# A change to a kernel

A Trainium2 kernel in raw Bass for eight cores. Each change is traced through the code before it is run; then its result is given, and at the end why.

## The inputs

From the reference program:

~~~python
D_MODEL = 2048
BATCH = 16
SEQ = 2048
DEPTH = 2
WIDTH_POOL = D_MODEL // 4
WIDTH_CONV = (3 * D_MODEL) // 8
WIDTH_SGU = D_MODEL - WIDTH_POOL - WIDTH_CONV
POOL_WINDOWS = (2, 4, 8, 16)
N_POOL_GROUPS = len(POOL_WINDOWS)
POOL_GROUP_DIM = WIDTH_POOL // N_POOL_GROUPS
CONV_WIDTH = 31
N_SGU_HEADS = 6
SGU_HEAD_DIM = WIDTH_SGU // N_SGU_HEADS
CHUNK = 128
D_FF = 4 * D_MODEL
IN_WIDTH = WIDTH_POOL + 2 * WIDTH_CONV + 2 * WIDTH_SGU
N_MOD = 6
LN_EPS = 1e-5
ALPHA = (2.0 * DEPTH) ** 0.25
BETA = (8.0 * DEPTH) ** -0.25
MOD_INIT = 0.5
kernel_name = 'hybrid_pool_conv_sgu_deepnorm_block'
def setup_inputs(seed: int = 0) -> dict:
    key = jax.random.key(seed)
    ks = jax.random.split(key, 24)
    f32 = jnp.float32
    nrm = lambda k, shape, s: jax.random.normal(k, shape, f32) * s
    L, D = DEPTH, D_MODEL
    return {
        'x': nrm(ks[0], (BATCH, SEQ, D), 1.0),
        'c': nrm(ks[1], (BATCH, D), 1.0),
        'w_mod': nrm(ks[2], (L, D, N_MOD * D), MOD_INIT * D ** -0.5),
        'b_mod': nrm(ks[3], (L, N_MOD * D), 0.02),
        'w_in': nrm(ks[4], (L, D, IN_WIDTH), D ** -0.5),
        'w_pool': nrm(ks[5], (L, N_POOL_GROUPS, POOL_GROUP_DIM, POOL_GROUP_DIM), POOL_GROUP_DIM ** -0.5),
        'ls_pool': 1.0 + nrm(ks[6], (L, WIDTH_POOL), 0.02),
        'conv_w': nrm(ks[7], (L, CONV_WIDTH, WIDTH_CONV), CONV_WIDTH ** -0.5),
        'conv_b': nrm(ks[8], (L, WIDTH_CONV), 0.02),
        'ln_conv_g': 1.0 + nrm(ks[9], (L, WIDTH_CONV), 0.02),
        'ln_conv_b': nrm(ks[10], (L, WIDTH_CONV), 0.02),
        'w_sgu': nrm(ks[11], (L, N_SGU_HEADS, CHUNK, CHUNK), CHUNK ** -0.5),
        'b_sgu': 1.0 + nrm(ks[12], (L, N_SGU_HEADS, CHUNK), 0.02),
        'ln_sgu_g': 1.0 + nrm(ks[13], (L, WIDTH_SGU), 0.02),
        'ln_sgu_b': nrm(ks[14], (L, WIDTH_SGU), 0.02),
        'w_out': nrm(ks[15], (L, D, D), BETA * D ** -0.5),
        'ln_mix_g': 1.0 + nrm(ks[16], (L, D), 0.02),
        'ln_mix_b': nrm(ks[17], (L, D), 0.02),
        'w_ff1': nrm(ks[18], (L, D, D_FF), D ** -0.5),
        'w_ff2': nrm(ks[19], (L, D_FF, D), BETA * D_FF ** -0.5),
        'ln_ff_g': 1.0 + nrm(ks[20], (L, D), 0.02),
        'ln_ff_b': nrm(ks[21], (L, D), 0.02),
    }
~~~

## The kernel

This version passes the check below. Parts that the changes do not touch are left out, as marked.

~~~python
import numpy as np
import concourse.bass as bass
import concourse.mybir as mybir
from concourse.bass_utils import run_bass_kernel_spmd
from contextlib import ExitStack
F32 = mybir.dt.float32
BF16 = mybir.dt.bfloat16
U8 = mybir.dt.uint8
I32 = mybir.dt.int32
F32R = mybir.dt.float32r
AF = mybir.ActivationFunctionType
ALU = mybir.AluOpType
D = 2048
KC = 16
T = 512
L_ALL = 2
# ... lines 17 to 24 left out
ALPHA = (2.0 * L_ALL) ** 0.25
EPS = 1e-5
EPSM = EPS / (ALPHA * ALPHA)
NCORES = 8
NGC = 192
NMU = NGC // 2
U_A, U_GV, U_ZU, U_OUT, U_F1, U_F2 = 0, 2, 8, 11, 19, 51
# ... lines 32 to 39 stand in the diff
        self.h = h
        self.count = 0
class Region:
    _all = {}
    def __init__(self, space, lo, hi, name=""):
        self.space, self.lo, self.hi, self.name = space, lo, hi, name
# ... lines 46 to 60 left out
class K:
# ... lines 62 to 70 left out
    def _waits(self, E, reads, writes):
        deps = {}
        def add(tk):
            s, v = tk
            if deps.get(s, 0) < v:
                deps[s] = v
# ... lines 77 to 93 left out
    def op(self, eng, fn, reads=(), writes=(), inc=True):
        if self.dry:
            return None
        E = self.eng[eng]
        self._waits(E, reads, writes)
        ins = fn()
        v = E.sem.count + 1
        if inc:
            ins.then_inc(E.sem.h, 1)
            E.sem.count += 1
        for R in reads:
            if R.r.get(E.sem, 0) < v:
                R.r[E.sem] = v
        for R in writes:
            R.w = (E.sem, v)
            R.r = {}
        return ins
    def dma(self, q, out, in_, reads, writes, sem, **kw):
        if self.dry:
            return None
        E = self.eng[q]
        self._waits(E, reads, writes)
        ins = E.h.dma_start(out=out, in_=in_, **kw)
        ins.then_inc(sem.h, 16)
        sem.count += 16
        for R in reads:
            R.r[sem] = sem.count
        for R in writes:
            R.w = (sem, sem.count)
            R.r = {}
        return ins
# ... lines 125 to 127 left out
class Buf:
    def __init__(self, arena_ap, lo, nbytes, name):
        self.a, self.lo, self.nbytes, self.name = arena_ap, lo, nbytes, name
        self.reg = Region("sb", lo, lo + nbytes, name)
        self._subs = {}
    def v(self, dt, lo=0, n=None):
        esz = 4 if dt in (F32, I32, F32R) else (2 if dt == BF16 else 1)
        if n is None:
            n = (self.nbytes - lo) // esz
        return self.a[:, self.lo + lo:self.lo + lo + n * esz].bitcast(dt)
    def sub(self, lo, nbytes):
        key = (lo, nbytes)
        if key not in self._subs:
            self._subs[key] = Region("sb", self.lo + lo, self.lo + lo + nbytes, f"{self.name}[{lo}]")
        return self._subs[key]
class Bg:
    def __init__(self, items, s0, s1):
        self.items, self.s0, self.s1, self.done = items, s0, s1, 0
    def pump(self, i):
        want = len(self.items) * (i + 1 - self.s0) / float(self.s1 - self.s0)
        while self.done < len(self.items) and self.done < want:
            self.items[self.done]()
            self.done += 1
    def flush(self):
        while self.done < len(self.items):
            self.items[self.done]()
            self.done += 1
def build_program(npair):
# ... lines 156 to 158 left out
        return nc.dram_tensor(name, shape, dt, kind=kind).ap()
# ... lines 160 to 177 left out
    with es:
        k = K(nc, es)
        ARENA = 225088
        arena = es.enter_context(nc.sbuf_tensor("arena", [128, ARENA], U8))[:, :]
        psum = es.enter_context(nc.psum_tensor("ps", [128, 8 * 512], F32))[:, :]
        banks = [psum[:, i * 512:(i + 1) * 512] for i in range(8)]
        bank_r = [Region("ps", i * 2048, (i + 1) * 2048, f"bank{i}") for i in range(8)]
        SUMB, SQB = 6, 7
        st = {}
# ... lines 187 to 191 left out
        def alloc(name, nbytes):
            lo = (cur[0] + 63) // 64 * 64
            cur[0] = lo + nbytes
            assert cur[0] <= ARENA, (name, cur[0])
# ... lines 196 to 202 stand in the diff
        uo = [U0]
        def ualloc(name, nbytes):
            lo = (uo[0] + 63) // 64 * 64
            uo[0] = lo + nbytes
            assert uo[0] <= U0 + USIZE, (name, uo[0] - U0)
            return Buf(arena, lo, nbytes, name)
        Y = [ualloc("yA", 16384), ualloc("yB", 16384)]
# ... lines 210 to 224 stand in the diff
        WPB = alloc("wpb", 512 * 2)
        CH = alloc("ch", 768 * 4)
# ... lines 227 to 236 stand in the diff
        C2B = alloc("c2b", 64)
        BMD = alloc("bmd", NGC * 4)
        CST = alloc("cst", 16)
# ... lines 240 to 244 left out
        def ppv(nm, l, i0=0, n=1):
            o, per = ppo[nm]
            a = o + l * per + i0
            return PP.v(F32)[:, a:a + n]
        csem = k.newsem("csem")
        NRS = 8
        ringsem = [k.newsem(f"ring{i}") for i in range(NRS)]
        ringsw = [k.newsem(f"ringsw{i}") for i in range(NRS)]
        stsem = [k.newsem(f"wst{i}") for i in range(NRS)]
# ... lines 254 to 260 left out
        cst = CST.v(F32)
        onef, oneb = ONEF.v(F32), ONEB.v(BF16)
        xT = [b_.v(F32).rearrange("p (k t) -> p k t", t=T) for b_ in X]
        hT = [b_.v(BF16).rearrange("p (k t) -> p k t", t=T) for b_ in HT]
        yT = [b_.v(BF16).rearrange("p (k t) -> p k t", t=T) for b_ in Y]
        h1T = [b_.v(BF16).rearrange("p (k t) -> p k t", t=T) for b_ in H1]
        UV = arena[:, U0:U0 + USIZE].bitcast(BF16)
        hg0 = HG[0].lo - U0
        assert HG[1].lo - HG[0].lo == 48 * HW * 2
        hg = UV[:, hg0 // 2:hg0 // 2 + 2 * 48 * HW].rearrange("p (b g t) -> p b g t", b=2, t=HW)
# ... lines 271 to 284 stand in the diff
        bmd = BMD.v(F32)
        def xr(b, kc):
            return X[b].sub(kc * 2048, 2048)
        def hr(b, kc):
            return HT[b].sub(kc * 1024, 1024)
        def yr(b, kc):
            return Y[b].sub(kc * 1024, 1024)
        def h1r(b, j):
            return H1[b].sub(j * 1024, 1024)
        def hgr(b, c):
            return HG[b].sub(c * 8 * HW * 2, 8 * HW * 2)
# ... lines 296 to 302 left out
        def dr(kind, g):
            if (kind, g) not in dreg:
                n = len(dreg)
                dreg[(kind, g)] = Region("dram", n, n + 1, f"{kind}{g}")
            return dreg[(kind, g)]
        order = []
        fetched = {}
# ... lines 310 to 316 stand in the diff
                return g < 3
            if kind == "c":
                return g < NCV
            return g < U_F1
        def ring_fill():
            if k.dry:
                return
            while ring["issued"] < len(order):
                kind, g = order[ring["issued"]]
# ... lines 326 to 329 left out
                lo = min(spots, key=lambda a: ring["last"].get(a, -1))
# ... lines 331 to 335 left out
                buf = ring["bufs"][key]
                rows = slice(g * 128, (g + 1) * 128)
# ... lines 338 to 340 left out
                elif kind == "k":
                    k.dma("sp", buf.v(F32), wk_d[rows, :], [], [buf.reg], ringsem[s])
                else:
                    f_d, b_d = {"w": (wsl_d, wb_d), "z": (wz_d, wzb_d), "c": (wcv_d, wcvb_d)}[kind]
                    cnt = fetched.get((kind, g), 0)
                    fetched[(kind, g)] = cnt + 1
                    need = 1 if late_store(kind, g) else 0
# ... lines 348 to 354 stand in the diff
                ring["bufs"][i] = buf
                ring["issued"] += 1
        def w_get(kind, g):
            if k.dry:
                order.append((kind, g))
                return None
            i = ring["taken"]
            assert order[i] == (kind, g), (order[i], kind, g)
# ... lines 363 to 369 stand in the diff
            ring["live"] = [e for e in ring["live"] if e[0] != w[0]]
            ring_fill()
        def precast(kind, g):
            w = w_get(kind, g)
            w_free(w)
        def mm16(wv, e0, wreg, rhs, rregs, bank, bankr, ks=range(KC)):
# ... lines 376 to 380 left out
        nop = lambda: None
        def setup():
            for buf, src in ((C2, c2_d), (BMD, bmod_d), (PP, pp_d)):
                k.dma("sp", buf.v(F32), src, [], [buf.reg], csem)
# ... lines 385 to 393 left out
            for l in range(L_ALL):
                for m, s1, o0 in ((1, 1.0, ALU.add), (4, 1.0, ALU.add), (2, 1.0 / ALPHA, ALU.mult),
                                  (5, 1.0 / ALPHA, ALU.mult)):
                    v = bmd[:, l * 96 + m * 16:l * 96 + m * 16 + 16]
# ... lines 398 to 409 stand in the diff
            w = w_get("k", l)
            if k.dry:
                return
            r = w[1].reg
# ... lines 414 to 423 stand in the diff
                bank, bankr = nextbank()
                k.op("pe", lambda: nc.tensor.matmul(bank[:, 0:nh * 128], lhsT=onef,
                                                   rhs=wsm[:, h0 * 128:(h0 + nh) * 128],
# ... lines 427 to 433 left out
        def mod_unit(u):
# ... lines 435 to 447 left out
            sc = 1.0 / ALPHA if m in (2, 5) else 1.0
# ... lines 449 to 460 left out
        def x_load(l, b, p, q):
            r0 = (b * npair + p) * 128
            k.dma("sp", X[b].v(F32, q * 8192, 2048), xsrc(l)[r0:r0 + 128, q * 2048:(q + 1) * 2048],
                  xreads(l, b, p, q), [xr(b, q * 4 + j) for j in range(4)], x0sem[b * 4 + q])
        def x_park(l, b, p, q):
            r0 = (b * npair + p) * 128
            dst = y_d if l == L_ALL - 1 else xp_d
            k.dma("act", dst[r0:r0 + 128, q * 2048:(q + 1) * 2048], X[b].v(F32, q * 8192, 2048),
                  [xr(b, q * 4 + j) for j in range(4)],
                  [dr("y" if l == L_ALL - 1 else "xp", (b * npair + p) * 4 + q)], psem[b * 4 + q])
# ... lines 471 to 476 left out
        def hstream_items(l, p):
            seq = [(b, kc) for b in range(2) for kc in range(KC)]
            def ld(i):
                b, kc = seq[i]
                r0 = (b * npair + p) * 128
                k.dma("sp", ft[i % 2][:, 0:T], xsrc(l)[r0:r0 + 128, kc * T:(kc + 1) * T],
                      xreads(l, b, p, kc // 4), [FT[i % 2].reg], xsem[i % 2])
            def use(i):
                b, kc = seq[i]
                h_op(b, l, S1M, SHM, kc, ft[i % 2][:, 0:T], FT[i % 2].reg)
# ... lines 487 to 493 stand in the diff
                     [ONEF.reg, ACC[b].reg], [bank_r[SUMB]])
# ... lines 495 to 513 stand in the diff
                    op0=ALU.mult, op1=ALU.add), [xr(b, kc), bank_r[SUMB]], [xr(b, kc)])
                k.op("dve", lambda: nc.vector.tensor_tensor(
                    out=xT[b][:, kc, :], in0=banks[SQB], in1=xT[b][:, kc, :], op=ALU.mult),
                    [xr(b, kc), bank_r[SQB]], [xr(b, kc)])
            def aff(kc):
                k.op("act", lambda: nc.scalar.activation(
                    out=xT[b][:, kc, :], in_=xT[b][:, kc, :], func=AF.Identity,
                    scale=ppv(gname, l, kc), bias=ppv(bname, l, kc)), [xr(b, kc), PP.reg], [xr(b, kc)])
# ... lines 522 to 528 left out
        def ln_ff_items(b, l, p):
            after = [None] * KC
            for q in range(4):
                after[q * 4 + 3] = lambda q=q: x_park(l, b, p, q)
            return main_ln_items(b, l, "lnfg", "lnfb", after)
# ... lines 534 to 550 left out
        def pair(n):
            l, p = n // npair, n % npair
            first = p == 0
            ticks, att, bgs = [], {}, []
            def at(t, fn):
                att.setdefault(t, []).append(fn)
# ... lines 557 to 566 left out
            def in_chunk(b, unit, half, evict, begin, end):
                def body(w):
                    bank, bankr = nextbank()
                    mm16(w[1].v(BF16), half * 2048, w[1].reg, lambda kc: hT[b][:, kc, :],
                         lambda kc: hr(b, kc), bank, bankr)
                    evict(bank, bankr)
                shared("in", "w", l * NU + unit, begin, end, body)
            def ev_gate(b, c):
                def f(bank, bankr):
                    k.op("act", lambda: nc.scalar.activation(out=ft[b][:, 0:T], in_=bank, func=AF.Sigmoid),
                         [bankr], [FT[b].reg])
                return f
# ... lines 579 to 587 stand in the diff
                          HP[b].v(BF16).rearrange("q (p s) -> q p s", s=64),
                          [HP[b].reg], [dr("hs", b * 6 + c)], hwsem[b])
                return f
            def hg_load(b, c):
                r0 = (b * 6 + c) * 128
                k.dma("sp", hg[:, b, c * 8:c * 8 + 8, HALO:HW],
                      hs_d[r0:r0 + 128, :].rearrange("q (g s) -> q g s", s=64),
                      [dr("hs", b * 6 + c)], [hgr(b, c)], hrsem[b * 6 + c])
            def hg_halo():
# ... lines 597 to 609 stand in the diff
                if k.dry:
                    return
# ... lines 612 to 614 left out
                for gi in range(4):
                    g = u * 4 + gi
                    for d in range(5):
# ... lines 618 to 624 stand in the diff
                k.op("dve", lambda: nc.vector.tensor_tensor(
                    out=CO[i].v(BF16).rearrange("q (g t) -> q g t", t=128),
                    in0=bank.rearrange("q (g t) -> q g t", t=128),
                    in1=ppv("cb", l, u * 4, 4).unsqueeze(2).to_broadcast([128, 4, 128]), op=ALU.add),
                    [bankr, PP.reg], [CO[i].reg])
                k.dma("sp", cs_d[c * 128:(c + 1) * 128, i * 512:(i + 1) * 512], CO[i].v(BF16),
                      [CO[i].reg], [dr("cs", u)], cwsem[i])
            def yc_load(b, c):
                k.dma("sp", yT[b][:, 4 + c, :].rearrange("q (p s) -> q p s", s=64),
# ... lines 634 to 701 stand in the diff
                if k.dry:
                    return
                bank, bankr = nextbank()
                k.op("pe", lambda: nc.tensor.matmul(bank, lhsT=wpb[:, g, :], rhs=yT[b][:, g, :], start=True,
# ... lines 706 to 709 left out
            def vgs(b, tb, i):
# ... lines 711 to 714 left out
                return VGR[b].v(F32), VGR[b].reg
            def zv(b, tb, i):
                def body(w):
                    wv = w[1].v(BF16)
# ... lines 719 to 725 stand in the diff
                    sm = S.v(F32)
                    v, vr = vgs(b, tb, i)
                    k.op("act", lambda: nc.scalar.activation(out=v, in_=bank[:, 0:256], func=AF.Gelu), [bankr], [vr])
                    k.op("dve", lambda: nc.vector.bn_stats(out=sm[:, i * 6:i * 6 + 6], in_=v), [vr, S.reg], [S.reg])
                    if i == 2:
                        SR = [S.reg]
# ... lines 732 to 737 left out
            def zfin(b, tb):
                S = SMALL[b * 4 + tb]
                sm = S.v(F32)
                SR = [S.reg]
# ... lines 742 to 752 stand in the diff
                         [bankr], [yr(b, 10 + h)])
                return f
            def sgu(b, h):
                if k.dry:
                    return
                bank, bankr = nextbank()
                for tb in range(4):
                    k.op("pe", lambda tb=tb: nc.tensor.matmul(
                        bank[:, tb * 128:(tb + 1) * 128], lhsT=vln[b][:, tb, h * 128:(h + 1) * 128],
                        rhs=wmt[:, h, :], start=True, stop=True),
                        [VLN[b].sub(tb * 1536, 1536), WMT.reg], [bankr], inc=(tb == 3))
                k.op("dve", lambda: nc.vector.scalar_tensor_tensor(
                    out=ft[b][:, 0:T].rearrange("p (b t) -> p b t", t=128),
                    in0=bank.rearrange("p (b t) -> p b t", t=128),
# ... lines 767 to 773 stand in the diff
                    bank, bankr = nextbank()
                    mm16(w[1].v(BF16), (oc % 2) * 2048, w[1].reg, lambda kc: yT[b][:, kc, :],
                         lambda kc: yr(b, kc), bank, bankr)
# ... lines 777 to 798 left out
            for c in range(6):
                for half, ev in ((0, ev_gate), (1, ev_val)):
                    for b in range(2):
# ... lines 802 to 813 stand in the diff
                        b, U_A + g // 2, g % 2, ev_a(b, g), g % 2 == 0 and b == 0, g % 2 == 1 and b == 1))
                    at(32 + 2 * g + b, lambda b=b, g=g: pmm(b, g))
            for i in range(3):
                for tb in range(4):
# ... lines 818 to 837 stand in the diff
                        ticks.append(lambda b=b, oc=oc: out_chunk(b, oc, oc % 2 == 0 and b == 0, oc % 2 == 1 and b == 1))
            else:
                for b in range(2):
                    for oc in range(KC):
# ... lines 842 to 870 left out
            else:
                for oc in range(KC):
                    for b in range(2):
                        ticks.append(lambda b=b, oc=oc: ff2(b, oc, 1, b == 0, b == 1))
                bgs.append(Bg(hstream_items((n + 1) // npair, (n + 1) % npair), 260, 290))
# ... lines 876 to 883 stand in the diff
                bgs.append(Bg(mod_items(range(27, 40)), 68, 98))
                bgs.append(Bg(mod_items(range(40, 48)), 108, 158))
                bgs.append(Bg([lambda u=u: precast("w", U_GV + u) for u in range(6)], 198, 258))
# ... lines 887 to 956 left out
        for pi in range(8):
# ... lines 958 to 964 left out
def _prep_shared(inp):
# ... lines 966 to 976 left out
    def pch(a, n):
        return f(a).reshape(L_ALL, n, 128).transpose(2, 0, 1).reshape(128, -1)
    names = dict(lncg="ln_conv_g", lncb="ln_conv_b", lnsg="ln_sgu_g", lnsb="ln_sgu_b", ls="ls_pool",
                 lnmg="ln_mix_g", lnmb="ln_mix_b", lnfg="ln_ff_g", lnfb="ln_ff_b")
# ... lines 981 to 996 stand in the diff
    maps = []
    for r in range(ncores):
# ... lines 999 to 1003 left out
def kernel(**inputs):
    B, S_, D_ = inputs["x"].shape
# ... lines 1006 to 1010 left out
~~~

## The check

Each version is built for the chip and then run in the instruction-level simulator with its race detector on. The run must end, and the outputs must be finite and agree with the reference within bounds. A version can fail by a data race, a semaphore race, a deadlock, NaN or inf, wrong values, a read of memory that it has not written, or a refusal by the build. The simulator fills memory that was never written with NaN and refuses most reads of bytes that still belong to an earlier tile.

## Change 1, to the kernel above

~~~diff
--- before.py
+++ after.py
@@ -32,8 +32,9 @@
 NU = 83
 PPN = (("lncg", 6), ("lncb", 6), ("lnsg", 6), ("lnsb", 6), ("ls", 4),
        ("lnmg", 16), ("lnmb", 16), ("lnfg", 16), ("lnfb", 16), ("cb", 48))
-NPP = L_ALL * sum(n for _, n in PPN)
-HALO = 4
+ROWI = L_ALL * sum(n for _, n in PPN)
+NPP = ROWI + 1
+HALO = 16
 HW = 64 + HALO
 class Sem:
     def __init__(self, h):
@@ -196,7 +197,7 @@
             return Buf(arena, lo, nbytes, name)
         X = [alloc("xA", 32768), alloc("xB", 32768)]
         HT = [alloc("hA", 16384), alloc("hB", 16384)]
-        USIZE = 69632
+        USIZE = 71168
         U0 = (cur[0] + 63) // 64 * 64
         UB = alloc("u", USIZE)
         H1 = [Buf(arena, U0, 32768, "h1A"), Buf(arena, U0 + 32768, 32768, "h1B")]
@@ -210,15 +211,14 @@
         HG = [ualloc("hgA", 48 * HW * 2), ualloc("hgB", 48 * HW * 2)]
         VLN = [ualloc("vlnA", 4 * 768 * 2), ualloc("vlnB", 4 * 768 * 2)]
         VGR = [ualloc(f"vg{i}", 1024) for i in range(2)]
-        AT = [ualloc("aA", 528 * 4), ualloc("aB", 528 * 4)]
+        AT = [ualloc("aA", 576 * 4), ualloc("aB", 576 * 4)]
         HP = [ualloc("hpA", 1024), ualloc("hpB", 1024)]
         CO = [ualloc("co0", 1024), ualloc("co1", 1024)]
         RG = alloc("ring", RING)
         ACC = [alloc("accA", 2048), alloc("accB", 2048)]
         ACQ = [alloc("acqA", 2048), alloc("acqB", 2048)]
         SQ = [alloc(f"sq{i}", 2048) for i in range(2)]
-        TMPA = alloc("tmpa", 2048)
-        FT = [alloc(f"ft{i}", 528 * 4) for i in range(2)]
+        FT = [alloc(f"ft{i}", 576 * 4) for i in range(2)]
         ONEF = alloc("onef", 512)
         ONEB = alloc("oneb", 256)
         WMT = alloc("wmt", 768 * 2)
@@ -227,10 +227,13 @@
         PP = alloc("pp", NPP * 4)
         DER = alloc("der", 6 * L_ALL * 32 * 4)
         INVC = alloc("invc", 256)
-        IOTA = Buf(arena, CO[0].lo, 64, "iota")
-        IOTF = Buf(arena, CO[0].lo + 64, 64, "iotf")
+        IOTA = Buf(arena, CO[0].lo, 512, "iota")
+        IOTF = Buf(arena, CO[1].lo, 512, "iotf")
+        VGP = Buf(arena, VGR[0].lo, 2048, "vgp")
+        HPP = Buf(arena, HP[0].lo, 2048, "hpp")
+        assert VGR[1].lo == VGR[0].lo + 1024 and HP[1].lo == HP[0].lo + 1024
         AHALO = alloc("ahalo", 2 * 64 * 4)
-        HHALO = alloc("hhalo", 2 * 48 * HALO * 2)
+        HHALO = alloc("hhalo", 2 * 48 * 4 * 2)
         SMALL = [alloc(f"small{i}", 128) for i in range(8)]
         SM2 = alloc("sm2", 64)
         C2 = alloc("c2", 128)
@@ -271,14 +274,15 @@
         vln = [b_.v(BF16).rearrange("p (b f) -> p b f", f=768) for b_ in VLN]
         aT = [b_.v(F32) for b_ in AT]
         ft = [b_.v(F32) for b_ in FT]
+        a8s = [v.rearrange("q (p s) -> q p s", s=72) for v in aT]
+        f8s = [v.rearrange("q (p s) -> q p s", s=72) for v in ft]
         sq = [b_.v(F32) for b_ in SQ]
         acc, acq = [b_.v(F32) for b_ in ACC], [b_.v(F32) for b_ in ACQ]
-        tmpa = TMPA.v(F32)
         wmt = WMT.v(BF16).rearrange("p (a t) -> p a t", t=128)
         wpb = WPB.v(BF16).rearrange("p (a t) -> p a t", t=128)
         ch = CH.v(F32).rearrange("p (a t) -> p a t", t=128)
         ahalo = AHALO.v(F32).rearrange("p (b g t) -> p b g t", b=2, t=16)
-        hhalo = HHALO.v(BF16).rearrange("p (b g t) -> p b g t", b=2, t=HALO)
+        hhalo = HHALO.v(BF16).rearrange("p (b g t) -> p b g t", b=2, t=4)
         invc = INVC.v(F32)
         c2b = C2B.v(BF16).rearrange("p (k b) -> p k b", b=2)
         der = DER.v(F32)
@@ -310,7 +314,7 @@
         ring = {}
         usz = {"w": UE * 2, "z": ZE * 2, "c": CE * 2, "m": UE * 2, "k": KE * 4}
         def ring_reset():
-            ring.update(issued=0, taken=0, live=[], bufs={}, last={})
+            ring.update(issued=0, taken=0, live=[], bufs={}, last={}, st={})
             fetched.clear()
         def late_store(kind, g):
             if kind == "z":
@@ -348,7 +352,7 @@
                     if cnt <= need:
                         k.dma("pool", buf.v(BF16), f_d[rows, :], [], [buf.reg], ringsw[s], max_dma_last_dim=8192)
                         if cnt == need:
-                            k.dma("sp", b_d[rows, :], buf.v(BF16), [buf.reg], [dr(kind, g)], stsem[s])
+                            ring["st"][i] = (b_d[rows, :], kind, g, s)
                     else:
                         k.dma("sp", buf.v(BF16), b_d[rows, :], [dr(kind, g)], [buf.reg], ringsem[s])
                 ring["live"].append((i, lo))
@@ -363,7 +367,11 @@
             ring_fill()
             assert ring["issued"] > i
             ring["taken"] += 1
-            return i, ring["bufs"].pop(i)
+            buf = ring["bufs"].pop(i)
+            if i in ring["st"]:
+                out, kind_, g_, s = ring["st"].pop(i)
+                k.dma("sp", out, buf.v(BF16), [buf.reg], [dr(kind_, g_)], stsem[s])
+            return i, buf
         def w_free(w):
             if k.dry:
                 return
@@ -398,12 +406,13 @@
                     k.op("dve", lambda v=v, s1=s1, o0=o0: nc.vector.tensor_scalar(
                         out=v, in0=v, scalar1=s1, scalar2=None, op0=o0), [BMD.reg], [BMD.reg])
         def setup2():
-            k.op("pool", lambda: nc.gpsimd.iota(IOTA.v(I32), pattern=[[1, 16]], base=1, channel_multiplier=0),
-                 [], [IOTA.reg])
-            k.op("dve", lambda: nc.vector.tensor_copy(out=IOTF.v(F32), in_=IOTA.v(I32)), [IOTA.reg], [IOTF.reg])
+            k.op("pool", lambda: nc.gpsimd.iota(IOTA.v(I32, 0, 16), pattern=[[1, 8], [8, 2]], base=1,
+                                                channel_multiplier=0), [], [IOTA.reg])
+            k.op("dve", lambda: nc.vector.tensor_copy(out=IOTF.v(F32, 0, 16), in_=IOTA.v(I32, 0, 16)),
+                 [IOTA.reg], [IOTF.reg])
             for g in range(4):
                 k.op("dve", lambda g=g: nc.vector.tensor_scalar(
-                    out=invc[:, g * 16:(g + 1) * 16], in0=IOTF.v(F32), scalar1=float(2 << g), scalar2=None,
+                    out=invc[:, g * 16:(g + 1) * 16], in0=IOTF.v(F32, 0, 16), scalar1=float(2 << g), scalar2=None,
                     op0=ALU.min), [IOTF.reg, INVC.reg], [INVC.reg])
             k.op("dve", lambda: nc.vector.reciprocal(out=invc, in_=invc), [INVC.reg], [INVC.reg])
         def layer_consts(l):
@@ -414,10 +423,14 @@
             wsm = w[1].v(F32, 0, 768)
             wp = w[1].v(F32, 3072, 512)
             bsr = w[1].v(F32, 5120, 768)
-            k.op("pool", lambda: nc.gpsimd.affine_select(
-                out=wsm.rearrange("p (a t) -> p a t", t=128), in_=wsm.rearrange("p (a t) -> p a t", t=128),
-                pattern=[[0, 6], [1, 128]], compare_op=ALU.is_ge,
-                fill=0.0, base=0, channel_multiplier=-1), [r], [r])
+            k.op("pool", lambda: nc.gpsimd.iota(IOTA.v(I32), pattern=[[1, 8], [8, 16]], base=0,
+                                                channel_multiplier=0), [], [IOTA.reg])
+            k.op("dve", lambda: nc.vector.tensor_copy(out=IOTF.v(F32), in_=IOTA.v(I32)), [IOTA.reg], [IOTF.reg])
+            k.op("dve", lambda: nc.vector.scalar_tensor_tensor(
+                out=wsm.rearrange("p (a t) -> p a t", t=128),
+                in0=IOTF.v(F32).unsqueeze(1).to_broadcast([128, 6, 128]), scalar=PP.v(F32)[:, ROWI:ROWI + 1],
+                in1=wsm.rearrange("p (a t) -> p a t", t=128), op0=ALU.is_ge, op1=ALU.mult),
+                [IOTF.reg, PP.reg, r], [r])
             k.op("pool", lambda: nc.gpsimd.tensor_copy(out=WMT.v(BF16), in_=wsm), [r], [WMT.reg])
             k.op("pool", lambda: nc.gpsimd.tensor_copy(out=WPB.v(BF16), in_=wp), [r], [WPB.reg])
             for h0, nh in ((0, 4), (4, 2)):
@@ -487,7 +500,7 @@
                 if i + 2 < len(seq):
                     ld(i + 2)
             return [lambda: (ld(0), ld(1))] + [lambda i=i: use(i) for i in range(len(seq))]
-        def ln_stats_items(b, nfeat, ec, fp):
+        def ln_stats_items(b, nfeat, eps, fp):
             inv = 1.0 / nfeat
             def sa():
                 k.op("pe", lambda: nc.tensor.matmul(banks[SUMB], lhsT=onef, rhs=acc[b], start=True, stop=True),
@@ -495,19 +508,18 @@
                 k.op("pe", lambda: nc.tensor.matmul(banks[SQB], lhsT=onef, rhs=acq[b], start=True, stop=True),
                      [ONEF.reg, ACQ[b].reg], [bank_r[SQB]])
             def sb():
-                k.op("act", lambda: nc.scalar.activation(out=tmpa, in_=banks[SUMB], func=AF.Square, scale=inv),
-                     [bank_r[SUMB]], [TMPA.reg])
                 k.op("dve", lambda: nc.vector.scalar_tensor_tensor(
-                    out=tmpa, in0=banks[SQB], scalar=inv, in1=tmpa, op0=ALU.mult, op1=ALU.subtract),
-                    [bank_r[SQB], TMPA.reg], [TMPA.reg])
-                k.op("act", lambda: nc.scalar.activation(out=tmpa, in_=tmpa, func=AF.Sqrt,
-                                                        bias=cst[:, ec:ec + 1], scale=1.0),
-                     [TMPA.reg, CST.reg], [TMPA.reg])
-            def sc():
-                k.op("dve", lambda: nc.vector.reciprocal(out=banks[SQB], in_=tmpa), [TMPA.reg], [bank_r[SQB]])
-            return [sa, sb, nop, sc] if fp else [sb, nop, sc]
+                    out=acc[b], in0=banks[SUMB], scalar=inv * inv, in1=banks[SUMB], op0=ALU.mult, op1=ALU.mult),
+                    [bank_r[SUMB]], [ACC[b].reg])
+                k.op("dve", lambda: nc.vector.scalar_tensor_tensor(
+                    out=acc[b], in0=banks[SQB], scalar=inv, in1=acc[b], op0=ALU.mult, op1=ALU.subtract),
+                    [bank_r[SQB], ACC[b].reg], [ACC[b].reg])
+                k.op("dve", lambda: nc.vector.tensor_scalar(
+                    out=banks[SQB], in0=acc[b], scalar1=eps, scalar2=-0.5, op0=ALU.add, op1=ALU.pow),
+                    [ACC[b].reg], [bank_r[SQB]])
+            return [sa, sb] if fp else [sb]
         def main_ln_items(b, l, gname, bname, after):
-            items = [nop] + ln_stats_items(b, float(D), 1, True)
+            items = [nop] + ln_stats_items(b, float(D), EPSM, True)
             def norm(kc):
                 k.op("dve", lambda: nc.vector.scalar_tensor_tensor(
                     out=xT[b][:, kc, :], in0=banks[SUMB], scalar=-1.0 / D, in1=xT[b][:, kc, :],
@@ -579,9 +591,7 @@
             def ev_val(b, c):
                 def f(bank, bankr):
                     k.op("dve", lambda: nc.vector.tensor_tensor(
-                        out=HP[b].v(BF16).rearrange("q (p s) -> q s p", s=64),
-                        in0=bank.rearrange("q (s p) -> q s p", p=8),
-                        in1=ft[b][:, 0:T].rearrange("q (s p) -> q s p", p=8), op=ALU.mult),
+                        out=HP[b].v(BF16), in0=bank, in1=ft[b][:, 0:T], op=ALU.mult),
                         [bankr, FT[b].reg], [HP[b].reg])
                     r0 = (b * 6 + c) * 128
                     k.dma("sp", hs_d[r0:r0 + 128, :].rearrange("(p c) (g s) -> (c g) p s", p=8, g=8),
@@ -597,13 +607,19 @@
                 for b in range(2):
                     rr = [hgr(b, c) for c in range(6)]
                     if first:
-                        k.op("pool", lambda: nc.gpsimd.memset(hg[:, b, :, 0:HALO], 0.0), [], rr)
+                        k.op("pool", lambda: nc.gpsimd.memset(hg[:, b, :, 0:HALO:4], 0.0), [], rr)
                     else:
-                        k.op("pool", lambda: nc.gpsimd.tensor_copy(out=hg[:, b, :, 0:HALO], in_=hhalo[:, b]),
+                        k.op("pool", lambda: nc.gpsimd.tensor_copy(out=hg[:, b, :, 0:HALO:4], in_=hhalo[:, b]),
                              [HHALO.sub(b * 384, 384)], rr)
+            def hg_fill(b, c):
+                g = slice(c * 8, c * 8 + 8)
+                k.op("dve", lambda: nc.vector.tensor_copy(
+                    out=hg[:, b, g, 0:16].rearrange("q g (j t) -> q g j t", t=4)[:, :, :, 1:4],
+                    in_=hg[:, b, g, HW - 16:HW].rearrange("q g (j t) -> q g j t", t=4)[:, :, :, 0:3]),
+                    [hgr(b, c)], [hgr(b, c)])
             def hg_save():
                 for b in range(2):
-                    k.op("pool", lambda: nc.gpsimd.tensor_copy(out=hhalo[:, b], in_=hg[:, b, :, HW - HALO:HW]),
+                    k.op("pool", lambda: nc.gpsimd.tensor_copy(out=hhalo[:, b], in_=hg[:, b, :, HW - 13:HW:4]),
                          [hgr(b, c) for c in range(6)], [HHALO.sub(b * 384, 384)])
             def conv(u):
                 w = w_get("c", l * NCV + u)
@@ -618,7 +634,7 @@
                         e0 = (gi * 5 + d) * 128
                         k.op("pe", lambda gi=gi, g=g, d=d, e0=e0: nc.tensor.matmul(
                             bank[:, gi * 128:(gi + 1) * 128], lhsT=wv[:, e0:e0 + 128],
-                            rhs=hg[:, :, g, HALO - d:HW - d], start=(d == 0), stop=(d == 4)),
+                            rhs=hg[:, :, g, HALO - 4 * d:HW - 4 * d], start=(d == 0), stop=(d == 4)),
                             [w[1].reg, hgr(0, c), hgr(1, c)], [bankr], inc=(gi == 3 and d == 4))
                 w_free(w)
                 i = u % 2
@@ -634,68 +650,89 @@
                       cs_d[c * 128:(c + 1) * 128, :].rearrange(
                           "(p c) (g b s) -> (c g) p b s", p=8, g=8, b=2)[:, :, b, :],
                       [dr("cs", 2 * c), dr("cs", 2 * c + 1)], [yr(b, 4 + c)], crsem[b * 6 + c])
+            def csb(c):
+                return SQ[c % 2].v(BF16, (c // 2 % 2) * 1024, 512), SQ[c % 2].sub((c // 2 % 2) * 1024, 1024)
             def csq(b, c):
-                k.op("act", lambda: nc.scalar.activation(out=HP[c % 2].v(BF16), in_=yT[b][:, 4 + c, :],
-                                                        func=AF.Square), [yr(b, 4 + c)], [HP[c % 2].reg])
+                v, vr = csb(c)
+                k.op("act", lambda: nc.scalar.activation(out=v, in_=yT[b][:, 4 + c, :], func=AF.Square),
+                     [yr(b, 4 + c)], [vr])
             def cstats(b, c):
+                v, vr = csb(c)
                 k.op("pe", lambda: nc.tensor.matmul(banks[SUMB], lhsT=oneb, rhs=yT[b][:, 4 + c, :],
                                                    start=(c == 0), stop=(c == 5)),
                      [ONEB.reg, yr(b, 4 + c)], [bank_r[SUMB]], inc=(c == 5))
-                k.op("pe", lambda: nc.tensor.matmul(banks[SQB], lhsT=oneb, rhs=HP[c % 2].v(BF16),
-                                                   start=(c == 0), stop=(c == 5)),
-                     [ONEB.reg, HP[c % 2].reg], [bank_r[SQB]], inc=True)
+                k.op("pe", lambda: nc.tensor.matmul(banks[SQB], lhsT=oneb, rhs=v, start=(c == 0), stop=(c == 5)),
+                     [ONEB.reg, vr], [bank_r[SQB]], inc=True)
+            def cnb(b, c):
+                if b == 0:
+                    return [ACC[0], ACQ[0], ACC[1], ACQ[1], SQ[0], SQ[1]][c]
+                return [ACC[1], ACQ[1], AT[0], AT[1], VGP, HPP][c]
             def conv_ln_items(b):
-                items = ln_stats_items(b, 768.0, 0, False)
+                items = ln_stats_items(b, 768.0, EPS, False)
                 def nrm(c):
-                    f = c % 2
+                    o = cnb(b, c)
+                    ov = o.v(F32, 0, T)
                     k.op("dve", lambda: nc.vector.scalar_tensor_tensor(
-                        out=aT[f][:, 0:T], in0=banks[SUMB], scalar=-1.0 / 768.0, in1=yT[b][:, 4 + c, :],
-                        op0=ALU.mult, op1=ALU.add), [yr(b, 4 + c), bank_r[SUMB]], [AT[f].reg])
-                    k.op("dve", lambda: nc.vector.tensor_tensor(
-                        out=aT[f][:, 0:T], in0=banks[SQB], in1=aT[f][:, 0:T], op=ALU.mult),
-                        [AT[f].reg, bank_r[SQB]], [AT[f].reg])
-                def act(c):
-                    f = c % 2
-                    k.op("act", lambda: nc.scalar.activation(
-                        out=yT[b][:, 4 + c, :].rearrange("q (s p) -> q p s", p=8),
-                        in_=aT[f][:, 0:T].rearrange("q (p s) -> q p s", s=64), func=AF.Silu,
-                        scale=ppv("lncg", l, c), bias=ppv("lncb", l, c)), [AT[f].reg, PP.reg], [yr(b, 4 + c)])
-                for c in range(0, 6, 2):
-                    items.append(lambda c=c: (nrm(c), nrm(c + 1), act(c), act(c + 1)))
-                return items
+                        out=ov, in0=banks[SUMB], scalar=-1.0 / 768.0, in1=yT[b][:, 4 + c, :],
+                        op0=ALU.mult, op1=ALU.add), [yr(b, 4 + c), bank_r[SUMB]], [o.reg])
+                    k.op("dve", lambda: nc.vector.tensor_tensor(out=ov, in0=banks[SQB], in1=ov, op=ALU.mult),
+                         [o.reg, bank_r[SQB]], [o.reg])
+                return items + [lambda c=c: nrm(c) for c in range(6)]
+            def conv_act(b):
+                for c in range(6):
+                    o = cnb(b, c)
+                    k.op("act", lambda c=c, o=o: nc.scalar.activation(
+                        out=yT[b][:, 4 + c, :], in_=o.v(F32, 0, T), func=AF.Silu,
+                        scale=ppv("lncg", l, c), bias=ppv("lncb", l, c)), [o.reg, PP.reg], [yr(b, 4 + c)])
             def ev_a(b, g):
                 def f(bank, bankr):
                     ahr = AHALO.sub((b * 4 + g) * 64, 64)
+                    ah = ahalo[:, b, g].rearrange("q (p s) -> q p s", s=2)
+                    a8 = a8s[b]
                     if first:
-                        k.op("pool", lambda: nc.gpsimd.memset(aT[b][:, 0:16], 0.0), [], [AT[b].reg])
+                        k.op("pool", lambda: nc.gpsimd.memset(a8[:, :, 0:8:4], 0.0), [], [AT[b].reg])
                     else:
-                        k.op("pool", lambda: nc.gpsimd.tensor_copy(out=aT[b][:, 0:16], in_=ahalo[:, b, g]),
+                        k.op("pool", lambda: nc.gpsimd.tensor_copy(out=a8[:, :, 0:8:4], in_=ah),
                              [ahr], [AT[b].reg])
-                    k.op("act", lambda: nc.scalar.activation(out=aT[b][:, 16:528], in_=bank, func=AF.Copy),
-                         [bankr, AT[b].reg], [AT[b].reg])
+                    k.op("act", lambda: nc.scalar.activation(
+                        out=a8[:, :, 8:72], in_=bank.rearrange("q (p s) -> q p s", s=64), func=AF.Copy),
+                        [bankr, AT[b].reg], [AT[b].reg])
+                    k.op("dve", lambda: nc.vector.tensor_copy(
+                        out=a8[:, :, 0:8].rearrange("q p (j t) -> q p j t", t=4)[:, :, :, 1:4],
+                        in_=a8[:, :, 64:72].rearrange("q p (j t) -> q p j t", t=4)[:, :, :, 0:3]),
+                        [AT[b].reg], [AT[b].reg])
                     w = 2 << g
-                    src, srcr = aT[b], AT[b].reg
+                    src, srcr = a8, AT[b].reg
+                    def add(dst, dstr, src, srcr, po, so, pi, si, np_, ns):
+                        k.op("dve", lambda: nc.vector.tensor_tensor(
+                            out=dst[:, po:po + np_, so:so + ns], in0=src[:, po:po + np_, so:so + ns],
+                            in1=src[:, pi:pi + np_, si:si + ns], op=ALU.add), [srcr, dstr], [dstr])
                     c = 1
                     i = 0
                     while c < w:
-                        dst, dstr = ft[i % 2], FT[i % 2].reg
-                        k.op("dve", lambda src=src, dst=dst, c=c: nc.vector.tensor_tensor(
-                            out=dst[:, 2 * c - 1:528], in0=src[:, 2 * c - 1:528], in1=src[:, c - 1:528 - c],
-                            op=ALU.add), [srcr], [dstr])
+                        dst, dstr = f8s[i % 2], FT[i % 2].reg
+                        if c < 8:
+                            add(dst, dstr, src, srcr, c, 0, 0, 0, 8 - c, 72)
+                            add(dst, dstr, src, srcr, 0, 4, 8 - c, 0, c, 68)
+                        else:
+                            add(dst, dstr, src, srcr, 0, 8, 0, 4, 8, 64)
                         src, srcr = dst, dstr
                         c *= 2
                         i += 1
+                    y8 = yT[b][:, g, :].rearrange("q (p s) -> q p s", s=64)
                     k.op("dve", lambda: nc.vector.scalar_tensor_tensor(
-                        out=yT[b][:, g, :], in0=src[:, 16:528], scalar=1.0 / w, in1=aT[b][:, 16:528],
+                        out=y8, in0=src[:, :, 8:72], scalar=1.0 / w, in1=a8[:, :, 8:72],
                         op0=ALU.mult, op1=ALU.subtract), [srcr, AT[b].reg], [yr(b, g)])
                     if first:
+                        sm8 = SM2.v(F32).rearrange("q (p s) -> q p s", s=2)
                         k.op("dve", lambda: nc.vector.tensor_tensor(
-                            out=SM2.v(F32), in0=src[:, 16:32], in1=invc[:, g * 16:(g + 1) * 16],
+                            out=sm8, in0=src[:, :, 8:16:4],
+                            in1=invc[:, g * 16:(g + 1) * 16].rearrange("q (p s) -> q p s", s=2),
                             op=ALU.mult), [srcr, INVC.reg], [SM2.reg])
                         k.op("dve", lambda: nc.vector.tensor_tensor(
-                            out=yT[b][:, g, 0:16], in0=SM2.v(F32), in1=aT[b][:, 16:32], op=ALU.subtract),
+                            out=y8[:, :, 0:8:4], in0=sm8, in1=a8[:, :, 8:16:4], op=ALU.subtract),
                             [SM2.reg, AT[b].reg], [yr(b, g)])
-                    k.op("pool", lambda: nc.gpsimd.tensor_copy(out=ahalo[:, b, g], in_=aT[b][:, 512:528]),
+                    k.op("pool", lambda: nc.gpsimd.tensor_copy(out=ah, in_=a8[:, :, 67:72:4]),
                          [AT[b].reg], [ahr])
                 return f
             def pmm(b, g):
@@ -719,7 +756,7 @@
                     bank, bankr = nextbank()
                     for kc in range(KC):
                         k.op("pe", lambda kc=kc: nc.tensor.matmul(
-                            bank[:, 0:256], lhsT=hT[b][:, kc, tb * 128:(tb + 1) * 128],
+                            bank[:, 0:256], lhsT=hT[b][:, kc, tb:T:4],
                             rhs=wv[:, kc * 256:(kc + 1) * 256], start=(kc == 0), stop=(kc == KC - 1)),
                             [w[1].reg, hr(b, kc)], [bankr], inc=(kc == KC - 1))
                     S = SMALL[b * 4 + tb]
@@ -742,11 +779,17 @@
                 k.op("dve", lambda: nc.vector.tensor_scalar(
                     out=sm[:, 22:23], in0=sm[:, 18:19], scalar1=sm[:, 21:22], scalar2=-1.0,
                     op0=ALU.mult, op1=ALU.mult), SR, SR)
-                for i in range(3):
+                for i in (2, 0, 1):
                     v, vr = vgs(b, tb, i)
-                    k.op("act", lambda i=i, v=v: nc.scalar.activation(
-                        out=vln[b][:, tb, i * 256:(i + 1) * 256], in_=v, func=AF.Identity,
-                        scale=sm[:, 21:22], bias=sm[:, 22:23]), [vr] + SR, [VLN[b].sub(tb * 1536 + i * 512, 512)])
+                    vo = vln[b][:, tb, i * 256:(i + 1) * 256]
+                    vor = VLN[b].sub(tb * 1536 + i * 512, 512)
+                    if b == 0:
+                        k.op("act", lambda i=i, v=v, vo=vo: nc.scalar.activation(
+                            out=vo, in_=v, func=AF.Identity, scale=sm[:, 21:22], bias=sm[:, 22:23]), [vr] + SR, [vor])
+                    else:
+                        k.op("dve", lambda i=i, v=v, vo=vo: nc.vector.tensor_scalar(
+                            out=vo, in0=v, scalar1=sm[:, 21:22], scalar2=sm[:, 22:23], op0=ALU.mult, op1=ALU.add),
+                            [vr] + SR, [vor])
             def ev_zu(b, h):
                 def f(bank, bankr):
                     k.op("act", lambda: nc.scalar.activation(out=yT[b][:, 10 + h, :], in_=bank, func=AF.Gelu),
@@ -767,7 +810,9 @@
                     scalar=ppv("lnsg", l, h), in1=ch[:, h, :].unsqueeze(1).to_broadcast([128, 4, 128]),
                     op0=ALU.mult, op1=ALU.add), [bankr, PP.reg, CH.sub(h * 512, 512)], [FT[b].reg])
                 k.op("dve", lambda: nc.vector.tensor_tensor(
-                    out=yT[b][:, 10 + h, :], in0=ft[b][:, 0:T], in1=yT[b][:, 10 + h, :], op=ALU.mult),
+                    out=yT[b][:, 10 + h, :].rearrange("q (r b) -> q b r", b=4),
+                    in0=ft[b][:, 0:T].rearrange("q (b r) -> q b r", b=4),
+                    in1=yT[b][:, 10 + h, :].rearrange("q (r b) -> q b r", b=4), op=ALU.mult),
                     [FT[b].reg, yr(b, 10 + h)], [yr(b, 10 + h)])
             def out_chunk(b, oc, begin, end):
                 def body(w):
@@ -802,12 +847,13 @@
                         ticks.append(lambda b=b, c=c, half=half, ev=ev: in_chunk(
                             b, U_GV + c, half, ev(b, c), half == 0 and b == 0, half == 1 and b == 1))
                 for b in range(2):
-                    at(4 * c + 3 + b, lambda b=b, c=c: hg_load(b, c))
-                at(4 * c + 8, lambda c=c: conv(2 * c))
-                at(4 * c + 10, lambda c=c: conv(2 * c + 1))
+                    at(4 * c + 5, lambda b=b, c=c: hg_load(b, c))
+                    at(4 * c + 9, lambda b=b, c=c: hg_fill(b, c))
+                at(4 * c + 10, lambda c=c: conv(2 * c))
+                at(4 * c + 12, lambda c=c: conv(2 * c + 1))
                 for b in range(2):
-                    at(4 * c + 12, lambda b=b, c=c: yc_load(b, c))
-            at(31, hg_save)
+                    at(4 * c + 14, lambda b=b, c=c: yc_load(b, c))
+            at(33, hg_save)
             for g in range(4):
                 for b in range(2):
                     ticks.append(lambda b=b, g=g: in_chunk(
@@ -818,20 +864,23 @@
                     for b in range(2):
                         ticks.append(lambda b=b, tb=tb, i=i: zv(b, tb, i))
                         if i == 2:
-                            at(49 + 2 * tb + b, lambda b=b, tb=tb: zfin(b, tb))
-            for h in range(6):
+                            at(50 + 2 * tb + b, lambda b=b, tb=tb: zfin(b, tb))
+            for h in range(0, 6, 2):
                 for b in range(2):
-                    ticks.append(lambda b=b, h=h: in_chunk(
-                        b, U_ZU + h // 2, h % 2, ev_zu(b, h), h % 2 == 0 and b == 0, h % 2 == 1 and b == 1))
-                    at(57 + 2 * h + b, lambda b=b, h=h: sgu(b, h))
+                    for h_ in (h, h + 1):
+                        ticks.append(lambda b=b, h=h_: in_chunk(
+                            b, U_ZU + h // 2, h % 2, ev_zu(b, h), h % 2 == 0 and b == 0, h % 2 == 1 and b == 1))
+                        at(min(67, len(ticks)), lambda b=b, h=h_: sgu(b, h))
             for c in range(6):
-                at(36 + c, lambda c=c: csq(0, c))
-                at(37 + c, lambda c=c: cstats(0, c))
-                at(53 + c, lambda c=c: csq(1, c))
-                at(54 + c, lambda c=c: cstats(1, c))
+                at(34 + c, lambda c=c: csq(0, c))
+                at(36 + c, lambda c=c: cstats(0, c))
+                at(50 + c, lambda c=c: csq(1, c))
+                at(52 + c, lambda c=c: cstats(1, c))
+            at(57, lambda: conv_act(0))
+            at(67, lambda: conv_act(1))
             assert len(ticks) == 68
-            bgs.append(Bg(conv_ln_items(0), 43, 52))
-            bgs.append(Bg(conv_ln_items(1), 60, 69))
+            bgs.append(Bg(conv_ln_items(0), 42, 49))
+            bgs.append(Bg(conv_ln_items(1), 58, 66))
             if n == 0:
                 for oc in range(KC):
                     for b in range(2):
@@ -876,8 +925,8 @@
             assert len(ticks) == 292
             if n > 0:
                 pl, pp_ = (n - 1) // npair, (n - 1) % npair
-                bgs.append(Bg(ln_ff_items(0, pl, pp_) + ln_ff_items(1, pl, pp_), 0, 24))
-                bgs.append(Bg([lambda b=b, q=q: x_load(l, b, p, q) for b in range(2) for q in range(4)], 30, 52))
+                bgs.append(Bg(ln_ff_items(0, pl, pp_) + ln_ff_items(1, pl, pp_), 0, 31))
+                bgs.append(Bg([lambda b=b, q=q: x_load(l, b, p, q) for b in range(2) for q in range(4)], 36, 60))
             extra = []
             if n == 0:
                 bgs.append(Bg(mod_items(range(16, 27)), 2, 66))
@@ -981,16 +1030,19 @@
     cb = f(inp["conv_b"]).reshape(L_ALL, 6, 16, 8).transpose(2, 0, 1, 3).reshape(1, 16, L_ALL * 48)
     cb = np.broadcast_to(cb, (8, 16, L_ALL * 48)).reshape(128, L_ALL * 48)
     pp = np.ascontiguousarray(np.concatenate([cb if nm == "cb" else pch(inp[names[nm]], n) for nm, n in PPN], axis=1))
-    wk = np.concatenate([np.concatenate([f(inp["w_sgu"])[l].transpose(2, 0, 1).reshape(128, 768),
+    pm = np.arange(128).reshape(16, 8).T.reshape(128)
+    pp = np.ascontiguousarray(np.concatenate([pp, pm.astype(np.float32)[:, None]], axis=1))
+    wk = np.concatenate([np.concatenate([f(inp["w_sgu"])[l][:, :, pm][:, pm].transpose(2, 0, 1).reshape(128, 768),
                                          f(inp["w_pool"])[l].transpose(1, 0, 2).reshape(128, 512),
-                                         np.broadcast_to(f(inp["b_sgu"])[l].reshape(1, 768), (128, 768))], axis=1)
+                                         np.broadcast_to(f(inp["b_sgu"])[l][:, pm].reshape(1, 768), (128, 768))], axis=1)
                          for l in range(L_ALL)], axis=0)
     return dict(wsl=wsl, wz=wz, wcv=wcv, wk=np.ascontiguousarray(wk), wmod=wmod, bmod=bmod, pp=pp), cT
 def _tile(x):
     B, S_, D_ = x.shape
-    return np.ascontiguousarray(x.reshape(B, S_ // T, T, KC, 128).transpose(0, 1, 4, 3, 2).reshape(-1, KC * T))
+    v = x.reshape(B, S_ // T, 4, 16, 8, KC, 128).transpose(0, 1, 6, 5, 4, 3, 2)
+    return np.ascontiguousarray(v.reshape(-1, KC * T))
 def _untile(y, S_):
-    return y.reshape(-1, S_ // T, 128, KC, T).transpose(0, 1, 4, 3, 2).reshape(-1, S_, D)
+    return y.reshape(-1, S_ // T, 128, KC, 8, 16, 4).transpose(0, 1, 6, 5, 4, 3, 2).reshape(-1, S_, D)
 def _maps(inputs, ncores):
     x = np.asarray(inputs["x"], dtype=np.float32)
     sh, cT = _prep_shared(inputs)
~~~

### Trace

1. Hunks in order.
- Constants: `ROWI`, `NPP = ROWI + 1`, `HALO` 4 to 16 (`HW` = 80).
- `USIZE` 71168. `AT` and `FT` grow to 576 fp32, and `TMPA` is removed.
- `IOTA`/`IOTF` (512 B) alias CO; `VGP` and `HPP` alias the VGR and HP pairs; `HHALO` keeps 4 columns.
- Views `a8s`, `f8s` are added.
- Ring: the bf16 store moves from `ring_fill` to `w_get`.
- `setup2`, `layer_consts`: permuted iota, and a mask made on DVE.
- `ln_stats_items`: squares on DVE from bank 6, `pow` into bank 7.
- `ev_val`, halo, `hg_fill`, `conv`: step-4 time layout.
- Conv LN: squares in SQ, results in `cnb`, activation in `conv_act`.
- `ev_a`, `zv`, `zfin`, `sgu`: permuted layout.
- Schedule: conv, zfin, sgu, statistics and background windows move.
- Host: x, y, w_sgu and b_sgu are permuted, and pp gains a column.

2. U space. Y 32768, HG 2·7680 = 15360 (48128), VLN 12288 (60416), VGR 2048 (62464), AT 4608 (67072), HP 2048 (69120), CO 2048 (71168). Every size is a multiple of 64, so `assert uo[0] <= U0 + USIZE` holds exactly. Outside U, +1536 for USIZE, −2048 for TMPA, +384 for FT, +8 for PP and −0 for HHALO (it was already 4 columns) sum to about −120 bytes, and the arena still fits.

3. Time layout. `_tile` puts time tb·128 + r·8 + p at position p·64 + r·4 + tb. One step of 8 in time is 4 columns, except at r = 0, where the source is r = 15 of tb−1. `hg_fill` copies columns 64..79, t = 0..2, to columns 0..15, t = 1..3, which is r = 12..15 of the previous tb. The t = 0 columns come from `HW - 13:HW:4`, or 67, 71, 75, 79, which are s = 51, 55, 59, 63, tb = 3. For d = 4, conv reads columns 0..63, and for d = 0 it reads 16..79. The conv layout is right. `_untile` inverts `_tile`.

4. Mask. Iota `[[1, 8], [8, 16]]` gives 8j + i at slot 16i + j, equal to `pm`. `ROWI` = 280 is the column after the old pp. `is_ge` then `mult` keeps t ≥ s, as before. `zv` takes lhsT columns `tb:T:4`, so its partition is p·16 + r, the same permutation, and `sgu` writes through `(r b) -> b r`. These agree. CO is live only between a conv's add and its store, and both stand in one call.

5. Pool sums. For c = 1 the second `add` covers p = 0 from column 4, so `f8s[0][:, 0, 0:4]` keeps old bytes. Is that never-written memory, or used? Sigmoid wrote `ft[b][:, 0:T]` in ticks 0..23, so it is finite. For w = 16 the last add reads 8-sums at columns 4..71. At columns 4..7 these need 4-sums at columns 0..3 only for p ≥ 4, which rest on elements p ≥ 1. The stale values never reach columns 8..71. `invc` slots (p, r) are computed from p + 8r + 1, matching `8:16:4`.

6. Ring store. In `w_get` it is issued after the unit's load with `[buf.reg]` read, and `w_free` frees the slot only after `w_get`. The later refetch waits on `dr(kind, g)`. Whether a refetch can be issued before its store is recorded depends on order lines that are left out.

7. LN statistics. `in0=banks[SUMB] ... in1=banks[SUMB]` gives one VectorE instruction two tensor inputs from PSUM. The Trainium skill's page on PSUM says at most one is allowed and that the second is read as zeros with no error. On the chip the product is then 0, so the variance loses its mean² term. Whether the build refuses it or the simulator returns the product is not stated there. The result stays finite: E[x²] ≥ 0 and eps is added. This is a possible value fault or refusal. The `pow` has one SBUF input and an fp32 PSUM output, which is legal.

8. Conv LN buffers for b = 0. `cnb(0, 4)` is SQ[0] and `cnb(0, 5)` is SQ[1], 2048 bytes each. `Bg(conv_ln_items(0), 42, 49)` has 7 items over 7 ticks: `sb` at 42, nrm(0) at 43, nrm(4) at 47, nrm(5) at 48. The reader is `at(57, lambda: conv_act(0))`. Does anything write SQ in ticks 49..56? `at(50 + c, lambda c=c: csq(1, c))` does. `csb(c)` returns `SQ[c % 2]` at offset `(c // 2 % 2) * 1024`:
- tick 50: SQ[0] bytes 0..1023
- tick 51: SQ[1] bytes 0..1023
- tick 52: SQ[0] bytes 1024..2047
- tick 53: SQ[1] bytes 1024..2047
- ticks 54, 55: the first halves again.

By tick 55 both buffers hold bf16 squares of batch 1.

9. Can the order inside a tick, or the region tracking, save step 8? The writers are two to seven ticks before the reader, so tick-internal order does not matter. Tracking by Region adds waits for the order as issued and preserves no old contents. So `conv_act(0)` reads pairs of batch 1's bf16 squares as fp32 for c = 4 and 5, and writes Silu of them to yT[0] chunks 8 and 9. All are finite and initialised. 256 of the 2048 mixed features of every b = 0 tile are wrong before `out_chunk`.

10. The b = 1 set: ACC[1], ACQ[1], AT, VGP, HPP. `sb` runs at 58, after `conv_act(0)` at 57 read ACC[1]. AT's last use is ev_a at tick 31. VGP is written by nrm(4) after zfin(1, 3) at 57, and HPP after the last `ev_val`. The 7 items over 58..65 finish by 64, before `at(67, ...)`. This set closes.

11. Tick collisions. `zv(b, tb, 2)` is tick 48 + 2tb + b, and `zfin(b, tb)` is now at 50 + 2tb + b, the tick of `zv(b, tb+1, 2)`. If i = 2 uses `VGR[b]`, as the printed return suggests, zfin must run before the tick body. But `min(67, len(ticks))` puts sgu(1, 5) at 67, the tick of its own `in_chunk`, so it must run after the body. The driver loop and part of `vgs` are left out. On that reading one of the two goes wrong under either order, and the `zfin` fault would be finite.

12. Weighing. The certain fault on every schedule is step 8: SQ[0] and SQ[1] are overwritten at ticks 50..55 before `conv_act(0)` reads them at 57. The waits are complete for the order as issued, so no race, hang or NaN follows from it. For `zfin`, step 11 points to the same class. Step 7 leaves a smaller chance that the build objects first. The forecast is finite outputs that differ from the reference.

Verdict before the run: it gives wrong values (chance of passing: 4 in 100).

### Result

The version was refused by the build.

~~~text
AssertionError: scalar_tensor_tensor: in0 and in1 cannot both be in PSUM; an instruction reads at most one non-scalar input from PSUM (copy one to SBUF first)
  line 150, in pump: self.items[self.done]()
  line 511, in sb: k.op("dve", lambda: nc.vector.scalar_tensor_tensor(
  line 100, in op: ins = fn()
  line 511, in <lambda>: k.op("dve", lambda: nc.vector.scalar_tensor_tensor(
~~~

## Trying a fix

Step 7 found it: in `sb`, `in0` and `in1` are both `banks[SUMB]`, two PSUM tensors where the message allows one. One factor must come from SBUF. Step 8's overwritten `SQ` and step 11's tick collisions, the latter likely faults, would fail next and are mended too.

~~~diff
--- before.py
+++ after.py
@@ -509,7 +509,10 @@
                      [ONEF.reg, ACQ[b].reg], [bank_r[SQB]])
             def sb():
+                k.op("dve", lambda: nc.vector.tensor_scalar(
+                    out=acc[b], in0=banks[SUMB], scalar1=inv * inv, scalar2=None, op0=ALU.mult),
+                    [bank_r[SUMB]], [ACC[b].reg])
                 k.op("dve", lambda: nc.vector.scalar_tensor_tensor(
-                    out=acc[b], in0=banks[SUMB], scalar=inv * inv, in1=banks[SUMB], op0=ALU.mult, op1=ALU.mult),
-                    [bank_r[SUMB]], [ACC[b].reg])
+                    out=acc[b], in0=banks[SUMB], scalar=1.0, in1=acc[b], op0=ALU.mult, op1=ALU.mult),
+                    [bank_r[SUMB], ACC[b].reg], [ACC[b].reg])
                 k.op("dve", lambda: nc.vector.scalar_tensor_tensor(
                     out=acc[b], in0=banks[SQB], scalar=inv, in1=acc[b], op0=ALU.mult, op1=ALU.subtract),
@@ -666,5 +669,5 @@
             def cnb(b, c):
                 if b == 0:
-                    return [ACC[0], ACQ[0], ACC[1], ACQ[1], SQ[0], SQ[1]][c]
+                    return [ACC[0], ACQ[0], ACC[1], ACQ[1], AT[0], AT[1]][c]
                 return [ACC[1], ACQ[1], AT[0], AT[1], VGP, HPP][c]
             def conv_ln_items(b):
@@ -865,5 +868,5 @@
                         ticks.append(lambda b=b, tb=tb, i=i: zv(b, tb, i))
                         if i == 2:
-                            at(50 + 2 * tb + b, lambda b=b, tb=tb: zfin(b, tb))
+                            at(49 + 2 * tb + b, lambda b=b, tb=tb: zfin(b, tb))
             for h in range(0, 6, 2):
                 for b in range(2):
@@ -871,5 +874,5 @@
                         ticks.append(lambda b=b, h=h_: in_chunk(
                             b, U_ZU + h // 2, h % 2, ev_zu(b, h), h % 2 == 0 and b == 0, h % 2 == 1 and b == 1))
-                        at(min(67, len(ticks)), lambda b=b, h=h_: sgu(b, h))
+                        at(len(ticks), lambda b=b, h=h_: sgu(b, h))
             for c in range(6):
                 at(34 + c, lambda c=c: csq(0, c))
~~~

The product now has one PSUM input. `AT` is free after tick 31, takes batch 0's last two results at ticks 47 and 48, is read at 57, and is rewritten for batch 1 only from 61. With `zfin` and `sgu` strictly between their producer and the next overwrite, either order inside a tick works. No space is added. The main risks are left-out lines: where `vgs` keeps its first two parts, the order of ring refetches, and the simulator's `pow`. Chance of passing: 66 in 100.

The patched version was refused by the build.

~~~text
DOES NOT COMPILE: (TensorScalarPtr: I-2739)Source Kernel "build_program:"File "kernel.py",line 520 [INTERNAL_ERROR] [NCC_IXCG864] ISA check failed
 6# 0x000055A4AFD0159B in bin/walrus_driver
[cut]
~~~

### A second try, on top of the first

The first fault is gone: `sb` is built, and a second one that it hid now shows. The first message put the `k.op` of the two-PSUM product at line 511. The patch set a three-line operation before it, so the product stands at 514, the subtraction at 517 and the `tensor_scalar` with `op1=ALU.pow` at 520, the line that the ISA check refuses. The message is cut and names no field. The change brought in that `pow`, written to `banks[SQB]`; it is the likely cause, since the neighbouring VectorE forms pass. A repair must supply the inverse root by accepted instructions. The passing kernel's `Sqrt` with a `cst` bias, then `reciprocal` into the bank, does so; `acc[b]` can stand in for the removed `tmpa`. Both callers pass the column again.

~~~diff
--- before.py
+++ after.py
@@ -501,5 +501,5 @@
                     ld(i + 2)
             return [lambda: (ld(0), ld(1))] + [lambda i=i: use(i) for i in range(len(seq))]
-        def ln_stats_items(b, nfeat, eps, fp):
+        def ln_stats_items(b, nfeat, ec, fp):
             inv = 1.0 / nfeat
             def sa():
@@ -518,10 +518,11 @@
                     out=acc[b], in0=banks[SQB], scalar=inv, in1=acc[b], op0=ALU.mult, op1=ALU.subtract),
                     [bank_r[SQB], ACC[b].reg], [ACC[b].reg])
-                k.op("dve", lambda: nc.vector.tensor_scalar(
-                    out=banks[SQB], in0=acc[b], scalar1=eps, scalar2=-0.5, op0=ALU.add, op1=ALU.pow),
-                    [ACC[b].reg], [bank_r[SQB]])
+                k.op("act", lambda: nc.scalar.activation(out=acc[b], in_=acc[b], func=AF.Sqrt,
+                                                        bias=cst[:, ec:ec + 1], scale=1.0),
+                     [ACC[b].reg, CST.reg], [ACC[b].reg])
+                k.op("dve", lambda: nc.vector.reciprocal(out=banks[SQB], in_=acc[b]), [ACC[b].reg], [bank_r[SQB]])
             return [sa, sb] if fp else [sb]
         def main_ln_items(b, l, gname, bname, after):
-            items = [nop] + ln_stats_items(b, float(D), EPSM, True)
+            items = [nop] + ln_stats_items(b, float(D), 1, True)
             def norm(kc):
                 k.op("dve", lambda: nc.vector.scalar_tensor_tensor(
@@ -672,5 +673,5 @@
                 return [ACC[1], ACQ[1], AT[0], AT[1], VGP, HPP][c]
             def conv_ln_items(b):
-                items = ln_stats_items(b, 768.0, EPS, False)
+                items = ln_stats_items(b, 768.0, 0, False)
                 def nrm(c):
                     o = cnb(b, c)
~~~

`Sqrt` with these `cst` columns and `reciprocal` into `banks[SQB]` both built in the passing kernel. `acc[b]` is dead after `sa`, and in the convolution norm until `nrm(0)` or the next batch's use, which the regions order. The convolution norm's item counts stay at 7, so its background windows hold. Another instruction of the change might still be refused, and `vgs` and the ring's left-out lines might still hide wrong values. Chance of passing: 66 in 100.

The patched version passed the check.

The last run confirms the build and the values of the patched version, which was not run on a chip. It cures both refusals. It gives up the VectorE-only `pow`, the later tick of `zfin`, and the one tick by which the change had moved the last `sgu` earlier (68 to 67). "would fail next" was false: line 520 failed next. The tick edits guessed at left-out lines, and no run tested them or the `AT` edit alone.

## Why change 1 failed

The deciding rule is the Trainium skill's, from its PSUM page: a VectorE instruction takes at most one tensor input from PSUM. Naming the same bank twice still makes two inputs. In the kernel before the change, ScalarE read bank 6 alone and put the square in `tmpa`, so the next VectorE instruction had only one PSUM input.

The second rule is the build's own: a legal operand layout does not make an instruction legal, because the whole instruction has to pass the ISA check as well. The add-and-`pow` form into `banks[SQB]` does not. The message as shown names no field, so the runs do not tell whether `pow` itself, its pairing with `add` or its use with a PSUM output is refused. The earlier `Sqrt` and `reciprocal` kept the kernel clear of it, and with them back the patched version builds.

On a chip. The build refuses this version, so no program exists and nothing reaches a chip.

The trace in hindsight. Step 7 reached the line and the rule, but left it as "a possible value fault or refusal". Step 12 then called it "a smaller chance" and put step 8 first. The refusal comes while instructions are emitted, before any value exists, so an operand breaking a stated limit should have outranked a value fault. The code before the change pointed the same way: it squared bank 6 into SBUF first.

Step 7 also called the `pow` "legal" from its operands alone. The run of the first try refused that instruction.

Step 8 found a further fault by reading. Step 11 found a likely one, which rests on the left-out driver loop and the left-out lines of `vgs`. The patched version has neither, but no run had either as its only fault. For step 11 it moves both `zfin` and `sgu`, so its pass does not tell which of the two, if either, was misplaced.

Step 1 lists `zfin` under the permuted layout, but its hunk only reorders the three parts and moves batch 1's scale and bias to VectorE.

Step 2 miscounts. `NPP` grows by one fp32, 4 bytes and not 8, and rounding to 64 absorbs it: 1120 and 1124 both end at the same 64-byte boundary from an aligned start. The net outside change is 1536 − 2048 + 384 = −128 bytes, not about −120. The fit is unaffected.

To carry over. For any VectorE instruction, check that `in0` and `in1` are not both PSUM tensors, even when they name the same bank (a pointer scalar does not count), and do not take a new operation such as `pow` as accepted from its operands alone. Rank such a fault, met by the build, above any wrong value found later in the schedule.
